# A change to a kernel

A Trainium2 kernel in raw Bass. Each change is traced through the code before it is run; then its result is given, and at the end why.

## The inputs

From the reference program:

~~~python
D_MODEL = 1024
BATCH = 1
SEQ = 256
DEPTH = 1
N_MEM = 256
EPS = 1e-6
MLSTM_HEADS = 4
MLSTM_HEAD_DIM = D_MODEL // MLSTM_HEADS
MLSTM_DIM = MLSTM_HEADS * MLSTM_HEAD_DIM
MLSTM_CHUNK = 128
CONV_WIDTH = 4
SGU_GROUPS = 8
SGU_GROUP_DIM = D_MODEL // SGU_GROUPS
SGU_DIM = SGU_GROUPS * SGU_GROUP_DIM
SGU_CHUNK = 128
N_BRANCH = 2
IN_WIDTHS = (2 * MLSTM_DIM, MLSTM_DIM, MLSTM_DIM, MLSTM_HEADS, MLSTM_HEADS, SGU_DIM, SGU_DIM, N_BRANCH * D_MODEL)
IN_DIM = sum(IN_WIDTHS)
SPLIT_POINTS = tuple(int(s) for s in np.cumsum(IN_WIDTHS)[:-1])
XATTN_HEADS = 4
XATTN_HEAD_DIM = D_MODEL // XATTN_HEADS
XATTN_DIM = XATTN_HEADS * XATTN_HEAD_DIM
MOE_GROUPS = 4
EXPERTS_PER_GROUP = 8
N_EXPERTS = MOE_GROUPS * EXPERTS_PER_GROUP
MOE_TOPK = 2
EXPERT_FF = D_MODEL // 2
MOE_BLOCK = 128
GRID_W = 64
CTX_LEN = 256
D_HYENA = 512
HYENA_ORDER = 2
FILTER_EMB = 33
FILTER_WIDTH = 64
FILTER_TARGET = 1e-2
FAST_DECAY_PCT = 0.3
SLOW_DECAY_PCT = 1.5
N_HEADS = 4
HEAD_DIM = 64
def setup_inputs(seed=0):
    out = dict(first_inputs(seed))
    for name, value in second_inputs(seed + 1).items():
        if name != "x":
            out[name + "_2"] = value
    return out
def setup_inputs(seed=0):
    import zlib
    import numpy as np
    out = dict(_drawn_inputs(seed))
    spreads = {}
    factors = {'norm_mix_g': 3.42,
     'b_gate': 8.0,
     'conv_b': 48.899,
     'mh_norm_g': 4.691,
     'sgu_norm_g': 5.064,
     'b_s': 4.104,
     'norm_x_g': 7.07,
     'norm_mem_g': 8.0,
     'b_rg': 64.0,
     'b_re': 37.744,
     'norm_f_g': 8.532,
     'b_ada_2': 3.325,
     'g_mix_post_2': 34.407,
     'g_ffn_pre_2': 2.725,
     'g_ffn_post_2': 36.074,
     'hy_conv_b_2': 28.69,
     'hy_f_b1_2': 18.183,
     'hy_f_b2_2': 19.125,
     'hy_f_b3_2': 4.639,
     'hy_f_freq_2': 25.343,
     'lambda_q1_2': 3.177,
     'lambda_k1_2': 170.824,
     'att_subln_g_2': 39.624,
     'norm_moe_g': 8.0,
     'w_rg': 3.051,
     'w_re': 3.004,
     'w1': 2.82,
     'g_mix_pre_2': 2.772,
     'hy_f_w1_2': 3.161,
     'hy_f_w2_2': 2.89,
     'hy_f_w3_2': 3.025,
     'lambda_q2_2': 8.0,
     'lambda_k2_2': 64.0}
    for name, (base, spread) in spreads.items():
        noise = np.random.default_rng([zlib.crc32(name.encode()), seed]).standard_normal(out[name].shape)
        drawn = base * np.exp(spread * noise) if base else spread * noise
        out[name] = __import__('jax').numpy.asarray(drawn.astype(out[name].dtype))
    for name, factor in factors.items():
        out[name] = (out[name] * factor).astype(out[name].dtype)
    return out
~~~

## The kernel

This version passes the check below. Parts that the changes do not touch are left out, as marked.

~~~python
from collections import deque
from contextlib import ExitStack
import concourse.bass as bass
from concourse import mybir
ALU = mybir.AluOpType
ACT = mybir.ActivationFunctionType
AX_X = mybir.AxisListType.X
F32 = mybir.dt.float32
F32R = mybir.dt.float32r
I32 = mybir.dt.int32
P = 128
D = 1024
# ... lines 13 to 43 left out
    for name, rows in sheet:
# ... lines 45 to 56 left out
        add(name, (lambda u, k=view.shape[1], n=view.shape[2]: u[:, 0:k * n].rearrange("p (k n) -> p k n", k=k), view))
# ... lines 58 to 81 left out
    before = len(units)
# ... lines 83 to 102 left out
def two_blocks(nc, w, out):
# ... lines 104 to 119 left out
    with ExitStack() as ctx:
        def sb(name, shape, dt=F32):
            return ctx.enter_context(nc.sbuf_tensor(name, shape, dt))
        def sem(name):
            return ctx.enter_context(nc.semaphore(name))
# ... lines 125 to 132 left out
        rows = sb("rows", [P, 4, D])
        ident = sb("ident", [P, P])
        ones = sb("ones", [P, P])
        before = sb("before", [P, P])
# ... lines 137 to 139 left out
        eps = sb("eps", [P, 1])
# ... lines 141 to 145 left out
        msq = sb("msq", [P, 24, 2])
# ... lines 147 to 160 left out
        PS = [ctx.enter_context(nc.psum_tensor(f"bank{b}", [P, 512], F32)) for b in range(8)]
# ... lines 162 to 220 left out
        hat1 = tiles(5120, NT, D)
# ... lines 222 to 252 left out
        EARLY = 2
        hidden_tok = tiles(4096, 2 * EARLY, 256)
# ... lines 255 to 265 left out
        part_read = sem("part_read")
        high_ready, low_ready = sem("high_ready"), sem("low_ready")
        act_high, act_low = sem("act_high"), sem("act_low")
        hidden_high, hidden_low = sem("hidden_high"), sem("hidden_low")
        early_high, early_low = sem("early_high"), sem("early_low")
        bank_free = [sem(f"bank_free{b}") for b in range(8)]
        unit_loaded = [sem(f"unit_loaded{r}") for r in range(R + 1)]
        first_piece = [sem(f"first_piece{q}") for q in range(4)]
        act_chain, dve_chain, pool_chain = sem("act_chain"), sem("dve_chain"), sem("pool_chain")
# ... lines 275 to 281 stand in the diff
            s[name] = sem(name)
        def moe_sems(tag):
            m = {n: sem(f"{tag}_{n}") for n in (
                "sel", "gate", "gathered", "gated", "upped", "turned", "down", "scattered",
                "xg", "gt", "h13", "sil", "hid", "y0", "y1", "low0", "low1", "acc")}
            m["loaded"] = [sem(f"{tag}_loaded{r}") for r in range(R + 1)]
            return m
        moe = moe_sems("moe")
        block = ctx.enter_context(nc.Block())
# ... lines 291 to 310 left out
        def chained(eng, chain):
            count = {}
            def did(ins, on=None, hold=True):
                which, value = on if isinstance(on, tuple) else (chain if on is None else on, None)
                ins.then_inc(which, 1)
                if value is None:
                    value = count[id(which)] = count.get(id(which), 0) + 1
                if hold:
                    eng.wait_ge(which, value)
            return did
        JOB = {}
# ... lines 322 to 324 left out
        def full(eng, name):
            b, n = JOB[name]
            eng.wait_ge(bank_full[b], n + 1)
            return PS[b]
        def emptied(eng, *names):
            for name in names:
                b, n = JOB[name]
# ... lines 332 to 334 left out
        def free(name):
            return bank_free[JOB[name][0]], JOB[name][1] + 1
        @block.tensor
        def _(pe):
# ... lines 339 to 341 left out
            def take(name, bank=None):
                b = jobs[0] % 8 if bank is None else bank
                if bank is None:
                    jobs[0] += 1
                n = uses[b]
                JOB[name] = (b, n)
                uses[b] += 1
                if n:
                    pe.wait_ge(bank_free[b], n)
                return PS[b]
            def give(name, mm):
                mm.then_inc(bank_full[JOB[name][0]], 1)
                given.append(JOB[name])
# ... lines 355 to 368 left out
            def quarter_at(name, q):
                return max(n for n, entry in enumerate(SPLIT) if entry[:2] == (name, q))
# ... lines 371 to 408 left out
            def split_quarter(name, q, acts, jobs, kn=KD, banks=None):
                if q == 0:
                    for n, (job, _) in enumerate(jobs):
                        take(job, None if banks is None else banks[n])
                quarter_ready(name, q)
                wts = weights(name, q, kn)
                for job, places in jobs:
                    mm = three_terms(PS[JOB[job][0]], places, q, acts, wts, kn)
# ... lines 417 to 431 left out
            def halves_split(n):
                def arrived(q):
                    if q in (0, 2):
                        pe.wait_ge(act_low, n - 2 + q)
# ... lines 436 to 441 left out
            def turn(names, src, hats=None, tiles_of=range(NT)):
                for t in tiles_of:
                    if hats is not None:
                        pe.wait_ge(s["norm_hat"], hats + t + 1)
                    for g in range(src.shape[2] // 512):
                        turn_block(names[2 * t + g], src, t, g)
# ... lines 448 to 503 left out
            pe.wait_ge(s["gate_rows"], 3)
# ... lines 505 to 548 left out
            for j in range(4):
                if j == 0:
                    pe.wait_ge(act_low, 8)
# ... lines 552 to 585 left out
            pe.wait_ge(s["filt_in"], 16 * 6)
# ... lines 587 to 599 left out
            pe.wait_ge(s["filt_sin"], 1)
# ... lines 601 to 614 left out
            pe.wait_ge(s["filt_sin"], 2)
            pe.wait_ge(s["hid_ones"], 1)
            pe.wait_ge(s["fw3_in"], 48)
# ... lines 618 to 629 left out
            def heads_out(q):
                pe.wait_ge(act_low, 21 + q)
# ... lines 632 to 671 left out
            def spectrum(n, bank=None):
                o, part, f = n // 4, n // 2 % 2, n % 2
                pe.wait_ge(s["hF_ready"], o + 1)
# ... lines 675 to 811 left out
            pe.wait_ge(act_low, 28)
# ... lines 813 to 830 left out
            def half_of_features(q):
                if q in (0, 2):
                    pe.wait_ge(act_low, 30 + q)
# ... lines 834 to 844 left out
            def filler(name, *qs):
                tag = {"p3": "p3", "p5": "p5", "p6": "gg0", "p7": "gg1", "p8": "gg2", "p9": "gg3"}[name]
                for q in qs:
                    split_quarter(name, q, hT_parts, token_jobs(tag), banks=(6, 7))
            def bank(name):
                while jobs[0] % 8 in (6, 7):
                    jobs[0] += 1
                return take(name)
            def transformed(o):
# ... lines 854 to 858 left out
                for part, tab in enumerate((fcos, fsin)):
# ... lines 860 to 906 left out
            def dscores(n):
                h, t = divmod(n, NT)
                for i in range(2):
                    ps = take(f"ds{n}{i}", 2 * (n % 2) + i)
                    give(f"ds{n}{i}", pe.matmul(ps[:], qT4[64 * i:64 * i + 64, h, t * P:(t + 1) * P], kT4[64 * i:64 * i + 64, h, :],
                                                start=True, stop=True))
            def turned_weights(n):
                pe.wait_ge(s["a_ready"], n + 1)
                ps = take(f"aT{n}", 4)
# ... lines 916 to 918 left out
            def attended(n):
                emptied(pe, f"aT{n}")
                ps = take(f"do{n}", 5)
# ... lines 922 to 943 left out
            pe.wait_ge(act_low, 34)
            def heads_turned(q):
                if q == 3:
                    pe.wait_ge(s["On_ready"], 8)
                    for t in range(NT):
                        ps = take(f"oT{t}")
# ... lines 950 to 955 left out
            pe.wait_ge(act_low, 36)
            wide = wide_jobs("atto")
            for job, _ in wide[0:2]:
                take(job)
            for q in range(4):
                quarter_ready("attup", q)
                for job, places in wide[0:2]:
                    mm = three_terms(PS[JOB[job][0]], places, q, oT_parts, weights("attup", q, 4), 4)
                    if q == 3:
                        give(job, mm)
            for job, places in wide[2:4]:
                take(job)
                for q in range(4):
                    mm = three_terms(PS[JOB[job][0]], places, q, oT_parts, weights("attup", q, 4), 4)
# ... lines 970 to 973 left out
                    if job == wide[3][0] and q == 1:
                        pe.wait_ge(s["comb2_ready"], 2)
                        turn([f"c2T{i}" for i in range(4)], comb2, tiles_of=(0,))
                if job == wide[2][0]:
                    give(job, mm)
            def mixed_out(t, j, q, terms):
                return three_terms(PS[JOB[f"mo{j}_{t}"][0]], [(0, 512, t, 0)], q, comb2T_parts, weights(f"mo{j}", q, KD), KD, terms)
            for j in range(2):
                take(f"mo{j}_0")
                for q in range(4):
                    quarter_high(f"mo{j}", q)
                    if j == 0 and q in (0, 2):
                        pe.wait_ge(act_low, 37 + q // 2)
# ... lines 987 to 1007 stand in the diff
                take(f"gut{j}_0")
                for q in range(4):
                    quarter_high(f"gu{j}", q)
# ... lines 1011 to 1017 stand in the diff
                    mm = first_units(0, q, j, LOW_WEIGHTS)
                give(f"gut{j}_0", mm)
                take(f"gut{j}_1")
                for q in range(4):
                    if j == 0 and q in (0, 2):
                        pe.wait_ge(act_low, 43 + q // 2)
                    mm = first_units(1, q, j, TERMS)
                    if q == 3:
                        give(f"gut{j}_1", mm)
                    quarter_read(f"gu{j}", q, mm, q == 3)
            def hidden_turned(j):
                emptied(pe, f"gut{j}_0", f"gut{j}_1")
                ps = take(f"guT{j}")
# ... lines 1031 to 1034 left out
            for j in range(EARLY, FC // 2):
                if EARLY < j <= 2 * EARLY:
                    hidden_turned(j - EARLY - 1)
                split_product(f"gu{j}", ff_parts, [(f"{nm}{j}", [(c * N, N, None, 256 * i + c * P) for c in range(2)])
                                                   for i, nm in enumerate(("gate", "up"))])
            accs = [[take(f"dn{half}_{t}") for half in range(2)] for t in range(NT)]
            def down_chunk(f, t, half):
                high, low = weights(f"dn{f // 4}", f % 4, 4)
                for n, (act_f, wts) in enumerate(((ff_high(f), high), (ff_high(f), low), (ff_low(f), high))):
# ... lines 1044 to 1046 left out
            for f in range(FC):
                if f < 2 * EARLY:
                    pe.wait_ge(early_low, f // 2 + 1)
                else:
                    pe.wait_ge(hidden_low, f // 2 + 1 - EARLY)
# ... lines 1052 to 1070 left out
        def _(dve):
            did = chained(dve, dve_chain)
            inverses, lows, act_lows = [0], [0], [0]
            def split_low(count=4):
                for _ in range(count):
                    n = lows[0]
                    lows[0] += 1
                    if lows[0] == POOL_LOWS[0]:
                        lows[0] += len(POOL_LOWS)
                    if n < len(SPLIT):
                        src, low, high = quarter(n)
                        dve.wait_ge(high_ready, n + 1)
                        dve.tensor_tensor(low, src, high, ALU.subtract).then_inc(low_ready, 1)
            def split_activations(parts, plain=actT, which=range(4)):
                for i in which:
                    act_lows[0] += 1
                    dve.wait_ge(act_high, act_lows[0])
                    dve.tensor_tensor(eighth(i, parts[1]), eighth(i, plain), eighth(i, parts[0]), ALU.subtract).then_inc(act_low, 1)
            def split_banks(names, parts, places, k=4):
                for name, place in zip(names, places):
# ... lines 1091 to 1095 left out
                    dve.sem_inc(act_low, 1)
            def inverse_rms():
                n = inverses[0]
                inverses[0] += 1
                dve.wait_ge(s["norm_rms"], n + 1)
                did(dve.reciprocal(msq[:, n, 1:2], msq[:, n, 0:1]))
                return msq[:, n, 1:2]
            def hat(dst, src, tiles_of=range(NT), by_place=False):
                for t in tiles_of:
                    inv = inverse_rms()
                    if by_place:
                        did(dve.tensor_scalar(dst[:, t, :].rearrange("p (k q) -> p k q", k=KD),
                                              src[:, t, :].rearrange("p (q k) -> p k q", k=KD), inv, None, ALU.mult), s["norm_hat"])
                    else:
                        did(dve.tensor_scalar(dst[:, t, :], src[:, t, :], inv, None, ALU.mult), s["norm_hat"])
            def turned_by_gain(names, dst, gain, which=range(4)):
                for i in which:
# ... lines 1113 to 1115 left out
                    did(dve.tensor_tensor(dst[:, 4 * g:4 * g + 4, t * P:(t + 1) * P], ps[:].rearrange("p (k n) -> p k n", k=4),
                                          gain[:, 4 * g:4 * g + 4].unsqueeze(2).broadcast_to([P, 4, P]), ALU.mult),
                        free(name), hold=False)
# ... lines 1119 to 1130 left out
            did(dve.tensor_copy(cols1[:], PS[JOB["sheet1"][0]][:, 0:S1_ROWS]), free("sheet1"))
# ... lines 1132 to 1141 left out
            def convolve(j):
                name = f"qk{j // 2}_{j % 2}"
                ps = full(dve, name)
                for sh in range(4):
                    for i in range(2):
                        c = 2 * j + i
                        src, dst = ps[:, i * N:(i + 1) * N], qkT[:, c, :]
                        if sh == 0:
                            did(dve.tensor_scalar(dst, src, cw[:, 3, c:c + 1], cb[:, c:c + 1], ALU.mult, ALU.add), hold=(i == 1))
                        else:
                            did(dve.scalar_tensor_tensor(out=dst[:, sh:N], in0=src[:, 0:N - sh], scalar=cw[:, 3 - sh, c:c + 1],
                                                         in1=dst[:, sh:N], op0=ALU.mult, op1=ALU.add),
                                free(name) if i == 1 and sh == 3 else None, hold=(i == 1))
            for j in range(5):
                convolve(j)
            irow, t1, t2 = rows[0:H, 3, 0:N], rows[0:H, 3, N:2 * N], rows[0:H, 3, 2 * N:3 * N]
# ... lines 1158 to 1162 left out
            did(dve.scalar_tensor_tensor(out=lrow, in0=t1, scalar=-1.0, in1=t1, op0=ALU.mult, op1=ALU.min), s["if_ready"])
# ... lines 1164 to 1168 left out
            did(dve.tensor_tensor(irow, irow, t1, ALU.subtract), s["gate_rows"])
            did(dve.tensor_tensor_scan(lrow, irow, irow, 0.0, ALU.max, ALU.max))
            did(dve.tensor_scalar(t2, lrow, -1.0, None, ALU.mult), s["gate_rows"])
            did(dve.tensor_tensor(t1, t1, lrow, ALU.add), s["gate_rows"])
# ... lines 1173 to 1212 left out
            def ada(j):
                name = f"adaB{j}"
                ps = full(dve, name)
                if j in (4, 5, 10, 11):
                    row = rows[:, 1 if j < 6 else 2, (j % 2) * 512:(j % 2 + 1) * 512]
# ... lines 1218 to 1222 left out
            dve.wait_ge(s["h_rms"], 1)
# ... lines 1224 to 1233 left out
            for t in range(NT):
                inv = inverse_rms()
# ... lines 1236 to 1310 left out
            dve.wait_ge(s["filt_in"], 16 * 6)
# ... lines 1312 to 1320 left out
            dve.wait_ge(s["lam_in"], 16 * 5)
            for i in range(2):
                did(dve.tensor_tensor(lam[:, 2 * i, :], lam[:, 2 * i, :], lam[:, 2 * i + 1, :], ALU.mult))
                did(dve.tensor_reduce(stat[:, 58 + i:59 + i], lam[:, 2 * i, :], AX_X, ALU.add), s["lam_dot"])
# ... lines 1325 to 1338 left out
            dve.wait_ge(s["lam_exp"], 1)
# ... lines 1340 to 1346 left out
            dve.wait_ge(s["fw3_in"], 48)
# ... lines 1348 to 1355 left out
                did(dve.scalar_tensor_tensor(out=bwd, in0=bwd, scalar=-2.0, in1=fwd, op0=ALU.mult, op1=ALU.add), s["hF_ready"])
# ... lines 1357 to 1489 left out
            def xg(n, half):
# ... lines 1491 to 1493 left out
                dve.tensor_tensor(xgT[:, 4 * half:4 * half + 4].rearrange("p k b c -> p k (b c)"),
                                  PS[half][:].rearrange("p (k c) -> p k c", k=KD // 2), g8, ALU.mult).then_inc(moe["xg"], 1)
# ... lines 1496 to 1506 left out
            def acc(n):
                for half in range(2):
                    for t in range(NT):
# ... lines 1510 to 1512 left out
                        dve.tensor_tensor(xs, xs, PS[6 + t][:], ALU.add).then_inc(moe["acc"], 1)
# ... lines 1514 to 1551 left out
            for t in range(NT):
                inv = inverse_rms()
# ... lines 1554 to 1562 left out
            def rotate(v, tiles_of=range(NT)):
                for t in tiles_of:
# ... lines 1565 to 1568 left out
                    for hf in range(2):
                        for r in range(2):
                            sn = rope[:, 1, t, r * 32 + hf * 16:r * 32 + hf * 16 + 16].unsqueeze(1).broadcast_to([P, 8, 16])
                            did(dve.tensor_tensor(b4[:, r::2, hf, :], a4[:, r::2, 1 - hf, :], sn, ALU.mult), hold=(hf == 1 and r == 1))
# ... lines 1573 to 1576 left out
            def convolve3(j):
                name = f"hy{j // 2}_{j % 2}"
                ps = full(dve, name)
                for i in range(2):
                    c = 2 * j + i
                    src, dst = ps[:, i * N:(i + 1) * N], uT[:, c, :]
                    did(dve.tensor_scalar(dst, src, hw[:, 1, c:c + 1], hb[:, c:c + 1], ALU.mult, ALU.add))
                    did(dve.scalar_tensor_tensor(out=dst[:, 1:N], in0=src[:, 0:N - 1], scalar=hw[:, 0, c:c + 1], in1=dst[:, 1:N],
                                                 op0=ALU.mult, op1=ALU.add))
                    did(dve.scalar_tensor_tensor(out=dst[:, 0:N - 1], in0=src[:, 1:N], scalar=hw[:, 2, c:c + 1], in1=dst[:, 0:N - 1],
# ... lines 1587 to 1602 left out
            def filtered(o):
                hr, hi = spectra[:, :, o, 0, :], spectra[:, :, o, 1, :]
                for f in range(2):
                    ur = full(dve, f"U{o}0{f}")
                    did(dve.tensor_tensor(Yre[:, f, :], ur[:], hr[:, f, :], ALU.mult), hold=False)
                    did(dve.tensor_tensor(Yim[:, f, :], ur[:], hi[:, f, :], ALU.mult), free(f"U{o}0{f}"), hold=False)
# ... lines 1609 to 1614 left out
            def gated_on(o):
                for t in range(NT):
# ... lines 1617 to 1619 left out
                    did(dve.tensor_tensor(Ytmp[:, t, :], src, rows[:, 3, o * 512:(o + 1) * 512], ALU.mult))
# ... lines 1621 to 1632 left out
            def tile_places(k):
                return [(slice(None), slice(0, 4), slice(t * P, (t + 1) * P)) for t in range(NT)]
# ... lines 1635 to 1639 left out
            def maxima(n):
                top, below, sums, mixing, inverse = columns(n)
                for i in range(2):
                    ps = full(dve, f"ds{n}{i}")
                    did(dve.tensor_reduce(top[:, i:i + 1], ps[:], AX_X, ALU.max), hold=(i == 1))
                did(dve.tensor_scalar(below, top, -0.125, None, ALU.mult), s["dmax"])
            def differ(n):
                top, below, sums, mixing, inverse = columns(n)
                dve.wait_ge(s["dexp"], 2 * (n + 1))
                did(dve.reciprocal(inverse, sums))
                did(dve.scalar_tensor_tensor(out=mixing, in0=inverse[:, 1:2], scalar=sums[:, 0:1], in1=stat[:, 63:64], op0=ALU.mult, op1=ALU.mult))
# ... lines 1651 to 1696 left out
                    g = G2[:, t, D + half * 512:D + (half + 1) * 512]
                    c = comb2[:, t, half * 512:(half + 1) * 512]
                    did(dve.tensor_tensor(g, g, ps[:], ALU.mult), free(nm))
                    did(dve.tensor_tensor(c, g, G2[:, t, half * 512:(half + 1) * 512], ALU.add), s["comb2_ready"])
            def eighths(t):
                return [(slice(None), slice(4 * g, 4 * g + 4), slice(t * P, (t + 1) * P)) for g in range(2)]
            filtered_gated(0)
            combined(0)
# ... lines 1705 to 1721 stand in the diff
            hat(hat1, x, (0,))
            split_low(1)
            turned_modulated(fT, ff_plain, 2, 16, 0, (0,))
            split_activations(ff_parts, ff_plain, (0, 1))
            post("mo", 1, 1, mixed)
            split_low(1)
            hat(hat1, x, (1,))
            split_low(1)
            turned_modulated(fT, ff_plain, 2, 16, 0, (2,))
            split_activations(ff_parts, ff_plain, (2, 3))
            split_low()
            def first_hidden(j, t):
                name = f"gut{j}_{t}"
                dve.wait_ge(s["gut_silu"], NT * j + t + 1)
                did(dve.tensor_tensor(hidden_tok[:, 2 * j + t, :], ffs[:, t, 256 * j:256 * (j + 1)], PS[JOB[name][0]][:, 256:512], ALU.mult),
                    free(name), hold=False)
            for j in range(EARLY):
# ... lines 1739 to 1742 left out
            did(dve.tensor_tensor(rows[:, 2, :], rows[:, 2, :], rows[:, 3, :], ALU.mult))
            def hidden_lows(j):
                dve.wait_ge(hidden_high, 2 * (j + 1 - EARLY))
# ... lines 1746 to 1748 left out
            def early_lows(j):
# ... lines 1750 to 1754 left out
                dve.sem_inc(early_low, 1)
            for j in range(EARLY, FC // 2):
# ... lines 1757 to 1761 left out
                if j > EARLY:
                    hidden_lows(j - 1)
                if EARLY < j <= 2 * EARLY:
                    early_lows(j - EARLY - 1)
# ... lines 1766 to 1771 left out
        def _(act):
            did = chained(act, act_chain)
            norms, highs = [0], [0]
            def split_high(count=4):
                for _ in range(count):
                    n = highs[0]
                    highs[0] += 1
                    if n < len(SPLIT):
                        src, low, high = quarter(n)
                        name, q, place, before_it = SPLIT[n]
                        if SLOT[name] == 0:
                            act.wait_ge(first_piece[q], 16)
                        elif q == 0:
                            i = SLOT[name]
                            act.wait_ge(unit_loaded[AT[i]], 16 * PARTS_UP_TO[i])
                        if before_it == "hT":
                            act.wait_ge(*UNIT_END[SLOT["hT"]])
                        elif before_it is not None:
                            act.wait_ge(*PART_END[before_it])
                        act.activation(high, src, ACT.Copy).then_inc(high_ready, 1)
# ... lines 1792 to 1799 left out
            def rms(src, dst, tiles_of=range(NT)):
                for t in tiles_of:
                    n = norms[0]
                    norms[0] += 1
                    did(act.activation(dst[:, t, :], src[:, t, :], ACT.Square, accum_out=msq[:, n, 0:1]))
                    did(act.activation(msq[:, n, 0:1], msq[:, n, 0:1], ACT.Sqrt, scale=1.0 / src.shape[2], bias=eps[:, 0:1]), s["norm_rms"])
            def rms_of_banks(tag, t, junk):
                n = norms[0]
                norms[0] += 1
# ... lines 1809 to 1817 stand in the diff
                if name == "conv_w":
                    src = src.rearrange("w (r p) -> (w r) p", p=P)
                else:
                    src = src.rearrange("(r p) -> r p", p=P)
                act.dma_start(sheet[o:o + n, :], src).then_inc(s["sheet1_in"], 16)
            act.wait_ge(s["consts"], 9)
            did(act.activation(msq[:, 23, 0:1], eps[:, 0:1], ACT.Sqrt))
            for t in range(NT):
                act.wait_ge(s[f"x{t}_in"], 16)
# ... lines 1827 to 1834 left out
            for i, nm in enumerate(("c_2", "c_ctx_2")):
                o, k = S1[nm]
                did(act.activation(scT[:, :, i], cols1[:, o:o + k], ACT.Silu), s["silu_c"])
            lrow = rows[0:H, 3, 3 * N:4 * N]
            def silu(j):
                emptied(act, f"qk{j // 2}_{j % 2}")
                did(act.activation(qkT[:, 2 * j:2 * j + 2, :], qkT[:, 2 * j:2 * j + 2, :], ACT.Silu), s["qk_ready"], hold=False)
# ... lines 1842 to 1853 left out
            act.wait_ge(s["if_ready"], 1)
            did(act.activation(lrow, lrow, ACT.Exp))
            did(act.activation(lrow, lrow, ACT.Ln, bias=ones[0:H, 0:1]), s["decay_cols"])
# ... lines 1857 to 1870 left out
            did(act.activation(stat[:, 24:32], stat[:, 16:24], ACT.Exp, scale=-1.0), s["decay_cols"])
            def decay_weights(h):
                emptied(act, f"mrow{h}")
                did(act.activation(E[:, 0:256], E[:, 0:256], ACT.Exp, bias=stat[:, 8 + h:9 + h]), s["E_ready"], hold=False)
                did(act.activation(E[:, 256:384], E[:, 256:384], ACT.Exp, bias=stat[:, 12 + h:13 + h]), s["E_ready"], hold=False)
            def gated(j, kind, dst, func):
                for t in range(NT):
                    nm = f"{kind}{j}_{t}"
                    ps = full(act, nm)
                    did(act.activation(dst[:, t, j * 512:(j + 1) * 512], ps[:], func), free(nm))
# ... lines 1881 to 1900 left out
            for h in range(H):
                for t in range(NT):
                    did(act.activation(G[:, 0, 0:DH], hq[:, h, t, :], ACT.Square, accum_out=stat[:, 32 + h * NT + t:33 + h * NT + t]))
            split_high(2)
            did(act.activation(stat[:, 32:40], stat[:, 32:40], ACT.Sqrt, scale=1.0 / DH, bias=eps[:, 0:1]), s["h_rms"])
# ... lines 1906 to 1908 left out
            act.wait_ge(s["mem_in"], 16)
            rms(memhat, tiles(12288, NT, D))
            for j in range(4):
                if j in (0, 1):
                    split_high(4 - 2 * j)
                for t in range(NT):
                    emptied(act, f"g{j}_{t}")
                    g = G[:, t, j * 512:(j + 1) * 512]
                    did(act.activation(g, g, ACT.Sigmoid), s["G_ready"], hold=False)
            def ada(j):
# ... lines 1919 to 1921 left out
                did(act.activation(ada_parts(j), ps[:], ACT.Copy), free(f"adaA{j}"), hold=False)
# ... lines 1923 to 1931 left out
            def values(j, tiles_of=range(NT)):
                for t in tiles_of:
# ... lines 1934 to 1938 left out
            eighth_places = [(slice(None), slice(4 * g, 4 * g + 4), slice(t * P, (t + 1) * P)) for t in range(NT) for g in range(2)]
# ... lines 1940 to 1946 left out
            did(act.activation(hid1, hid1, ACT.Sin), s["filt_sin"])
            split_high()
            act.wait_ge(s["filt_arg"], 2)
            did(act.activation(hid1, hid1, ACT.Sin), s["filt_sin"])
# ... lines 1951 to 1960 left out
            act.wait_ge(s["lam_dot"], 2)
# ... lines 1962 to 1968 left out
            def exponentials(h):
# ... lines 1970 to 1974 left out
                for t in range(NT):
                    did(act.activation(pXs[h % 2][:, t, :], ps[:, t * N:(t + 1) * N], ACT.Exp, scale=DH ** -0.5, bias=stat[:, o + 2 + t:o + 3 + t],
                                       accum_out=stat[:, o + 4 + t:o + 5 + t]), s["xexp"])
                act.sem_inc(free(f"xs{h}")[0], 1)
# ... lines 1979 to 2012 left out
            def gt(n):
# ... lines 2014 to 2017 left out
                act.activation(selT, PS[1][:, 0:N], ACT.Copy).then_inc(moe["gt"], 1)
            def h(n, j):
                reach(act, moe["upped"], 2 * n + j + 1)
                reach(act, moe["turned"], 2 * n)
                act.activation(h13[:, j, :].rearrange("p (k q) -> p k q", k=KF),
                               PS[2][:].rearrange("p (q k) -> p k q", k=KF), ACT.Copy).then_inc(moe["h13"], 1)
            def sil(n, j):
                reach(act, moe["turned"], 2 * n + j + 1)
                reach(act, moe["hid"], 2 * n + j)
                act.activation(silT[:, j], PS[3][:].rearrange("p (k a c) -> p k a c", k=KF, a=2)[:, :, 0, :], ACT.Silu)\
                   .then_inc(moe["sil"], 1)
            def high(n, half):
# ... lines 2030 to 2032 left out
                act.activation(yB[0][:, half * 512:(half + 1) * 512], PS[4 + half][:], ACT.Copy, scale=slot_gate)\
# ... lines 2034 to 2058 left out
            for t in range(NT):
                act.wait_ge(s["x_new"], t + 1)
# ... lines 2061 to 2064 left out
            def evicted(tag, dst, first=0):
                for t in range(NT):
                    name = f"{tag}_{t}"
                    ps = full(act, name)
                    did(act.activation(dst[:, first + t, :], ps[:], ACT.Copy), free(name), hold=False)
# ... lines 2070 to 2074 left out
            for t in range(NT):
                for i in (1, 2):
                    ps = full(act, f"utok{t}{i}")
                    did(act.activation(UT[:, t, i * 512:(i + 1) * 512], ps[:], ACT.Copy), free(f"utok{t}{i}"), hold=False)
# ... lines 2079 to 2082 left out
            def tile_places(k):
                return [(slice(None), slice(0, 4), slice(t * P, (t + 1) * P)) for t in range(NT)]
            split_banks(["zT0", "zT1"], zT_parts, tile_places(4))
            full(act, "qT1")
            for t in range(NT):
                ps = full(act, f"qT{t}")
                did(act.activation(qT4[:, :, t * P:(t + 1) * P], ps[:].rearrange("p (h n) -> p h n", h=H), ACT.Copy), free(f"qT{t}"), hold=False)
            split_high(2)
            full(act, "kT3")
            for t in range(4):
                ps = full(act, f"kT{t}")
                did(act.activation(kT4[:, :, t * P:(t + 1) * P], ps[:].rearrange("p (h n) -> p h n", h=H), ACT.Copy), free(f"kT{t}"), hold=False)
            def gate_columns(j):
                act.wait_ge(s["Y_ready"], 8)
                for t in range(NT):
                    nm = f"gg{j}_{t}"
                    ps = full(act, nm)
                    did(act.activation(G2[:, t, j * 512:(j + 1) * 512], ps[:], ACT.Copy), free(nm), hold=False)
            gate_columns(0)
            def exponentials(n):
# ... lines 2103 to 2106 left out
                for i in range(2):
                    nm = f"ds{n}{i}"
                    ps = full(act, nm)
                    did(act.activation(P12[:, n % 2, i, :], ps[:], ACT.Exp, scale=0.125, bias=stat[:, o + 2 + i:o + 3 + i],
                                       accum_out=stat[:, o + 4 + i:o + 5 + i]), s["dexp"])
                    act.sem_inc(free(nm)[0], 1)
            exponentials(0)
            for n in range(H * NT):
# ... lines 2115 to 2122 left out
                did(act.activation(aT[:, n % 2], ps[:].rearrange("p (k n) -> p k n", k=4), ACT.Copy), free(f"aT{n}"), hold=False)
            split_high(3)
            act.wait_ge(s["O_clamped"], 1)
            for n in range(H * NT):
                h, t = divmod(n, NT)
                o = Oc[:, t, h * DV:(h + 1) * DV]
                did(act.activation(o, o, ACT.Square, scale=OSCALE, accum_out=stat[:, 32 + n:33 + n]), s["O_rms"] if n == 7 else None)
            split_high(2)
            act.wait_ge(s["O_ms"], 1)
            did(act.activation(stat[:, 32:40], stat[:, 32:40], ACT.Sqrt), s["O_rms"])
            gate_columns(3)
            split_high(3)
            def gates(t):
                for half in range(2):
                    emptied(act, f"gg{2 * half}_{t}", f"gg{2 * half + 1}_{t}")
                    g = G2[:, t, half * D:(half + 1) * D]
                    did(act.activation(g, g, ACT.Sigmoid), s["G2_ready"], hold=False)
# ... lines 2140 to 2143 left out
            did(act.activation(stat[:, 58:59], eps[:, 0:1], ACT.Sqrt))
            split_high()
            def eighths(t):
                return [(slice(None), slice(4 * g, 4 * g + 4), slice(t * P, (t + 1) * P)) for g in range(2)]
            split_banks(["c2T0", "c2T1"], comb2T_parts, eighths(0))
            split_high()
            split_banks(["c2T2", "c2T3"], comb2T_parts, eighths(1))
            fT = [f"fT{i}" for i in range(4)]
            def modulated(names, dst, n):
                t, g = divmod(n, 2)
                ps = full(act, names[n])
                for j in range(4):
                    k = 4 * g + j
# ... lines 2157 to 2172 stand in the diff
                ps = full(act, f"gut{j}_{t}")
                did(act.activation(ffs[:, t, 256 * j:256 * (j + 1)], ps[:, 0:256], ACT.Silu), s["gut_silu"], hold=False)
            for j in range(EARLY):
                for t in range(NT):
                    first_silu(j, t)
                split_high()
            def hidden_highs(j):
                emptied(act, f"up{j}")
                for f in (2 * j, 2 * j + 1):
# ... lines 2182 to 2186 left out
            for j in range(EARLY, FC // 2):
                split_high()
                ps = full(act, f"gate{j}")
                if j < 2 * EARLY:
                    emptied(act, *[f"gut{i}_{j - EARLY}" for i in range(EARLY)])
# ... lines 2192 to 2194 left out
                if j > EARLY:
                    hidden_highs(j - 1)
                if EARLY < j <= 2 * EARLY:
                    early_highs(j - EARLY - 1)
# ... lines 2199 to 2204 left out
        def _(pool):
            did = chained(pool, pool_chain)
            pool.memset(eps[:], EPS).then_inc(s["consts"], 1)
# ... lines 2208 to 2226 left out
            pool.dma_start(rows[:, 0, :], w["mh_norm_g"].broadcast_to([P, D])).then_inc(s["rows1_in"], 16)
            pool.dma_start(rows[:, 1, :], w["sgu_norm_g"].broadcast_to([P, D])).then_inc(s["rows1_in"], 16)
# ... lines 2229 to 2249 left out
            for i in range(2):
                pool.dma_start(rows[:, 2 + i, :], w["b_gate"][:, i * D:(i + 1) * D].broadcast_to([P, D])).then_inc(s["rowsp_in"], 16)
            for t in range(NT):
                full(pool, f"num{H - 1}{t}")
            pool.dma_start(memhat, w["mem"][0].rearrange("(t p) n -> p t n", p=P)).then_inc(s["mem_in"], 16)
            did(pool.memset(work[64:65, 384:640], 1.0), s["hid_ones"])
            pool.dma_start(featT, w["feat"]).then_inc(s["filt_in"], 16)
            pool.dma_start(fw1, w["hy_f_w1_2"][0]).then_inc(s["filt_in"], 16)
            pool.dma_start(fw2, w["hy_f_w2_2"][0]).then_inc(s["filt_in"], 16)
            for i, nm in enumerate(("hy_f_b1_2", "hy_f_b2_2", "hy_f_freq_2")):
                pool.dma_start(fcol[:, i:i + 1], w[nm][0].rearrange("(p a) -> p a", a=1)).then_inc(s["filt_in"], 16)
# ... lines 2261 to 2266 left out
            pool.dma_start(rows[:, 0, :], w["norm_f_g"].rearrange("(a n) -> a n", a=1).broadcast_to([P, D])).then_inc(s["rows2_in"], 16)
            pool.dma_start(rows[:, 1, :], w["b_ada_2"][:, 2 * D:3 * D].broadcast_to([P, D])).then_inc(s["rows2_in"], 16)
            pool.dma_start(rows[:, 2, :], w["b_ada_2"][:, 5 * D:6 * D].broadcast_to([P, D])).then_inc(s["rows2_in"], 16)
            pool.dma_start(rows[:, 3, :], w["g_mix_post_2"].broadcast_to([P, D])).then_inc(s["rows2_in"], 16)
            for i, nm in enumerate(("lambda_q1_2", "lambda_k1_2", "lambda_q2_2", "lambda_k2_2")):
                pool.dma_start(lam[:, i, :], w[nm].broadcast_to([P, 64])).then_inc(s["lam_in"], 16)
            pool.dma_start(subg[:], w["att_subln_g_2"].broadcast_to([P, DV])).then_inc(s["lam_in"], 16)
# ... lines 2274 to 2276 left out
            pool.dma_start(fw3[0:64, :], w["hy_f_w3_2"][0]).then_inc(s["fw3_in"], 16)
            pool.dma_start(fw3[64:65, :], w["hy_f_b3_2"]).then_inc(s["fw3_in"], 16)
            pool.dma_start(decay, w["decay"].rearrange("(t p) n -> p t n", p=P)).then_inc(s["fw3_in"], 16)
# ... lines 2280 to 2285 left out
            pool.dma_start(rows[:, 3, :], w["hy_bias_2"].rearrange("a o n -> a (o n)").broadcast_to([P, D])).then_inc(s["rowsh_in"], 16)
# ... lines 2287 to 2289 left out
            pool.dma_start(rows[:, 3, :], w["g_ffn_post_2"].broadcast_to([P, D])).then_inc(s["rowsh_in"], 16)
        @block.sync
        def _(sp):
# ... lines 2293 to 2344 left out
            for t in range(NT):
                for half in range(2):
                    c = slice(half * 512, (half + 1) * 512)
                    sp.wait_ge(s["x_new"], 6 + 2 * t + half + 1)
# ... lines 2349 to 2356 left out
def shape_tables():
# ... lines 2358 to 2370 left out
    inv = (10000.0 ** (-np.arange(16, dtype=f4) / f4(16))).astype(f4)
# ... lines 2372 to 2390 left out
~~~

## The check

Each version is built for the chip and then run in the instruction-level simulator with its race detector on. The run must end, and the outputs must be finite and agree with the reference within bounds. A version can fail by a data race, a semaphore race, a deadlock, NaN or inf, wrong values, a read of memory that it has not written, or a refusal by the build. The simulator fills memory that was never written with NaN and refuses most reads of bytes that still belong to an earlier tile.

## Change 1, to the kernel above

~~~diff
--- before.py
+++ after.py
@@ -275,7 +275,7 @@
         s = {}
         for name in ("E_ready G_ready O_rms On_ready SVn_ready Y_ready Z_ready a_ready choice_ready "
                      "comb2_ready comb_ready consts count_ready gmoe_in ctx_in decay_cols dexp dmax down filt_arg "
-                     "filt_in hid_ones fw3_in filt_sin gate_rows hF_ready h_rms if_ready lam_dot lam_exp lam_in mem_in "
+                     "filt_in squared hid_ones fw3_in filt_sin gate_rows hF_ready h_rms if_ready lam_dot lam_exp lam_in mem_in "
                      "misc_in norm_hat norm_rms out_stored p_ready qk_ready order_ready pick_ready G2_ready O_ms O_clamped rope_done rope_in "
                      "route_exp route_in rows1_in rows2_in rows_g rowsh_in rowsp_in sheet1_in sheet2_in silu_c "
                      "gut_silu dft_in pool_low upped wroute_in x0_in x1_in x_new xexp xmax ").split():
@@ -987,21 +987,27 @@
                     mixed_out(0, j, q, HIGH_WEIGHTS)
             pe.wait_ge(s["comb2_ready"], 4)
             turn([f"c2T{i}" for i in range(4)], comb2, tiles_of=(1,))
-            for j in range(2):
+            def low_terms(j):
                 for q in range(4):
                     quarter_low(f"mo{j}", q)
                     mm = mixed_out(0, j, q, LOW_WEIGHTS)
                 give(f"mo{j}_0", mm)
-            pe.wait_ge(act_low, 40)
-            for j in range(2):
-                take(f"mo{j}_1")
-                for q in range(4):
+            def second_tile(j, *qs):
+                for q in qs:
                     mm = mixed_out(1, j, q, TERMS)
                     if q == 3:
                         give(f"mo{j}_1", mm)
                     quarter_read(f"mo{j}", q, mm, q == 3)
-                    if j == 1 and q == 1:
-                        turn([f"fT{i}" for i in range(4)], hat1, hats=12, tiles_of=(0,))
+            low_terms(0)
+            pe.wait_ge(act_low, 40)
+            take("mo0_1")
+            second_tile(0, 0, 1)
+            low_terms(1)
+            second_tile(0, 2, 3)
+            take("mo1_1")
+            second_tile(1, 0, 1)
+            turn([f"fT{i}" for i in range(4)], hat1, hats=12, tiles_of=(0,))
+            second_tile(1, 2, 3)
             def first_units(t, q, j, terms):
                 return three_terms(PS[JOB[f"gut{j}_{t}"][0]], [(0, 512, t, 0)], q, ff_parts, weights(f"gu{j}", q, KD), KD, terms)
             for j in range(EARLY):
@@ -1011,7 +1017,8 @@
                     if j == 0 and q in (0, 2):
                         pe.wait_ge(act_low, 41 + q // 2)
                     first_units(0, q, j, HIGH_WEIGHTS)
-            turn([f"fT{i}" for i in range(4)], hat1, hats=12, tiles_of=(1,))
+                    if j == EARLY - 1 and q == 2:
+                        turn([f"fT{i}" for i in range(4)], hat1, hats=12, tiles_of=(1,))
             for j in range(EARLY):
                 for q in range(4):
                     quarter_low(f"gu{j}", q)
@@ -1705,17 +1712,21 @@
             filtered_gated(1)
             split_banks(["c2T0", "c2T1"], comb2T_parts, eighths(0))
             combined(1)
-            split_low(2)
+            split_low(4)
             split_banks(["c2T2", "c2T3"], comb2T_parts, eighths(1))
-            split_low(6)
+            split_low(4)
+            squares = [0]
             def post(tag, t, row, dst):
+                halves = [slice(half * 512, (half + 1) * 512) for half in range(2)]
+                for half, c in enumerate(halves):
+                    squares[0] += 1
+                    dve.wait_ge(s["squared"], squares[0])
+                    did(dve.tensor_tensor(dst[:, t, c], full(dve, f"{tag}{half}_{t}")[:], rows[:, row, c], ALU.mult))
                 inv = inverse_rms()
-                for half in range(2):
-                    name = f"{tag}{half}_{t}"
-                    c = slice(half * 512, (half + 1) * 512)
-                    did(dve.scalar_tensor_tensor(out=dst[:, t, c], in0=PS[JOB[name][0]][:], scalar=inv, in1=rows[:, row, c],
-                                                 op0=ALU.mult, op1=ALU.mult), free(name))
-                    did(dve.tensor_tensor(x[:, t, c], x[:, t, c], dst[:, t, c], ALU.add), s["x_new"], hold=False)
+                for half, c in enumerate(halves):
+                    dve.sem_inc(free(f"{tag}{half}_{t}")[0], 1)
+                    did(dve.scalar_tensor_tensor(out=x[:, t, c], in0=dst[:, t, c], scalar=inv, in1=x[:, t, c],
+                                                 op0=ALU.mult, op1=ALU.add), s["x_new"], hold=False)
             fT = [f"fT{i}" for i in range(4)]
             post("mo", 0, 1, mixed)
             split_low(1)
@@ -1809,9 +1820,11 @@
                 sums = stat[:, 2 * t:2 * t + 2]
                 for half in range(2):
                     ps = full(act, f"{tag}{half}_{t}")
-                    did(act.activation(junk[:, t, half * 512:(half + 1) * 512], ps[:], ACT.Square, accum_out=sums[:, half:half + 1]))
-                did(act.activation(msq[:, n, 0:1], sums[:, 0:1], ACT.Identity, bias=sums[:, 1:2]))
-                did(act.activation(msq[:, n, 0:1], msq[:, n, 0:1], ACT.Sqrt, scale=1.0 / D, bias=eps[:, 0:1]), s["norm_rms"])
+                    did(act.activation(junk[:, t, half * 512:(half + 1) * 512], ps[:], ACT.Square, accum_out=sums[:, half:half + 1]),
+                        s["squared"])
+                    if half == 0:
+                        did(act.activation(sums[:, 0:1], sums[:, 0:1], ACT.Identity, scale=1.0 / D, bias=eps[:, 0:1]))
+                did(act.activation(msq[:, n, 0:1], sums[:, 1:2], ACT.Sqrt, scale=1.0 / D, bias=sums[:, 0:1]), s["norm_rms"])
             for name, n in SHEET1:
                 o = S1[name][0]
                 src = w[name] if name == "c_ctx_2" else w[name][0]
@@ -2157,16 +2170,18 @@
                     did(act.activation(dst[:, k, t * P:(t + 1) * P], ps[:, j * P:(j + 1) * P], ACT.Identity,
                                        scale=gsc[:, 2, k:k + 1], bias=adaT[:, 16 + k, 0:1]), free(names[n]) if j == 3 else None, hold=False)
             rms_of_banks("mo", 0, hat1)
-            split_high(2)
+            split_high(1)
             act.wait_ge(s["x_new"], 4)
             rms(x, hat1, (0,))
-            split_high(4)
+            split_high(2)
             modulated(fT, ff_plain, 1)
             split_activations(fT, ff_parts, ff_plain, (0, 1))
+            split_high(1)
             rms_of_banks("mo", 1, hat1)
             split_high(2)
             act.wait_ge(s["x_new"], 6)
             rms(x, hat1, (1,))
+            split_high(2)
             modulated(fT, ff_plain, 3)
             split_activations(fT, ff_parts, ff_plain, (2, 3))
             def first_silu(j, t):
~~~

### Trace

1. The diff, in order.
   - (a) Name list: new semaphore `squared`.
   - (b) PE, mo part: the low terms of mo1_0 move behind quarters 0 and 1 of mo0_1. This touches banks mo*_0, mo*_1, fT0/1 and the part reads.
   - (c) PE, gu part: the turn of hat1 tile 1 moves from after the j loop to after j=1, q=2.
   - (d) DVE: `split_low(2)`/`split_low(6)` becomes 4/4.
   - (e) DVE `post`: the product bank*row now comes before the inverse rms. The bank release becomes `sem_inc`, and the residual add absorbs `inv`.
   - (f) ACT `rms_of_banks`: squares signal `squared`. The sum of the two halves is folded into scale and bias of the Sqrt.
   - (g) ACT: split_high counts 2,4,2 become 1,2,1,2,2.

2. Semaphore `squared`. Is it created, and counted alike on both sides? `s[name] = sem(name)` creates it. ACT increments it once per half through `did(..., s["squared"])`, so mo tile 0 gives 1,2 and mo tile 1 gives 3,4. DVE's `squares = [0]` is kept outside `post`, so it waits for 1,2, then 3,4, then 5 and up for the last posts. Only ACT increments it, in its own program order, and `hold` makes ACT wait for each value. One value has one source, so no other increment can meet the wait. The call sites of the last posts are left out; `x_new` is awaited by SP at 7 to 10, which fits two more posts.

3. The bank reads. DVE's `tensor_tensor(dst[:, t, c], full(...)[:], rows...)` reads bank mo0_0 while ACT may square mo1_0. Can both engines be on one bank? DVE starts half 0 only after `squared` 1, which the Square of half 0 posts on completion. Half 1 likewise waits for 2. ACT never returns to those banks: the Identity and Sqrt touch only `sums`, `msq` and `eps`. The Trainium skill on PSUM wants separation by bank, and that holds. Operands: one PSUM input and one SBUF input, output in SBUF, which is legal.

4. Bank release. `free(name)` was posted by the stt; now `dve.sem_inc(free(...)[0], 1)` is executed by the sequencer. Can it fire while the product still reads the bank? The skill warns that sequencer increments do not follow completion. Here each product is `did(...)` with `hold=True`, so `eng.wait_ge(dve_chain, value)` passes before the increment. ACT's read is covered by `squared`. The increment is still one per use. `did` with a tuple takes its value from `free` rather than from its counter, so no later hold value on `bank_free` shifts.

5. The new add: `out=x, in0=dst, scalar=inv, in1=x`. `dst` was written by held products; `inv` by the held reciprocal in `inverse_rms`. x = x + (ps*row)*inv equals the earlier x + (ps*inv)*row up to rounding. In-place on identical elements. `x_new` goes up once per half: with ACT's `wait_ge(x_new, 4)` and 6, mo tile 0 gives 3,4 and tile 1 gives 5,6. `hat` reads x only after a `norm_rms` that ACT posts behind `x_new`, so `hold=False` is safe.

6. The folded statistics. Half 0: the Square is held, then Identity turns `sums[:,0]` into s0/D + eps, in place and held. Half 1 writes `sums[:,1]`. Sqrt gives sqrt(s1/D + s0/D + eps), which is the old value. The bias column is ready, since that `did` holds. `msq[:, n, 0:1]` is written once before `norm_rms`. No stale read remains.

7. Does the earlier write of `dst` overrun something? If junk and dst shared bytes, half 0 of junk is complete before `squared`, and half 1 of dst waits for the second. For mo tile 0 the write may now precede the PE's mo1_0 low terms; those read comb2T parts and mo1 weights, both read again for mo1_1 after the old `post` could write. For the last posts, the placement of dst and the PE chunk order are left out.

8. PE bank order. Old takes: mo0_0, mo1_0, c2T2, c2T3, mo0_1, mo1_1, fT0, fT1, gut0_0, gut1_0, fT2, fT3. New: mo0_1, mo1_1, then fT0/1; gut1_0 is taken before q=0 of j=1, and fT2/3 follow at q=2. The order is identical, so with b for the first bank, gut0_0 still reuses b after mo0_0, and gut1_0 reuses b+1. The fT turn in the middle of gut1_0's group writes b+2 and b+3, so no `first_mm` clears the open group. The same holds for mo1_0's group, left open across mo0_1 in b+4.

9. PE low terms. `second_tile(0,0,1)` uses low mo0 weights: `low_terms(0)` has passed `quarter_low("mo0", q)` for all q. `second_tile(1,...)` comes after `low_terms(1)`. Quarter reads keep the order mo0 q0..3, mo1 q0..3. Each mo0 quarter is read by its low pass before `quarter_read`, and mo1's low pass precedes mo1's reads. `act_low` 40 still precedes every tile 1 use. mo0_0 and mo1_0 are each given after q=3.

10. Can DVE and PE block each other? PE waits for `act_low` 40 after the mo0 lows. DVE gives four lows, then split_banks c2T2/3. Those banks were turned before `low_terms(0)`, so DVE needs nothing later from PE there. mo1's lows come from the second `split_low(4)`, before `post`.

11. Can ACT's smaller counts starve DVE? Let A be the highs issued before `rms_of_banks("mo",0)`, L the lows before the first `split_low(4)`. DVE needs L+8 highs before `post`; ACT now gives A+1 before it waits for `x_new` 4 (formerly A+2). PE passes `quarter_high` for all eight mo quarters before it turns c2T2/3, and ACT passed `split_banks(["c2T2","c2T3"])` before that point, so A covers the end of mo. `full(mo1_0)` needs mo's lows, so L+8 reaches at least that end. If L+8 is exactly that end, A+1 suffices. The absolute counts are left out, so an offset of two cannot be excluded by print.

12. The rest under L+8 ≤ A. L+9 and L+10 need at most A+2; ACT reaches A+3 before `modulated(...,1)`. L+11 follows `post("mo",1)`, with ACT at A+4 before that rms and A+6 before `x_new` 6. L+12 needs A+4. L+16 needs A+8, reached before `modulated(...,3)`. The sum 8 is unchanged, and every prefix is at most the old one, so waits on slot reuse are no earlier.

13. The moved fT turn. PE waits for `norm_hat` 14 after gu1 q2, which needs high A+7 if A is the end of mo. ACT issues A+7 and A+8 after `rms(x, hat1, (1,))` and before `modulated(fT, ff_plain, 3)`. That rms needs `x_new` 6, from mo0_1/mo1_1, given by PE before gu. DVE's hat of tile 1 follows low L+11 only. No cycle forms. The gu1 q3 pass then runs with A+8 already issued.

14. Weighing. Synchronisation of the new `post`, the statistics and the bank order all close. The riskiest new access is the DVE read of a mo bank beside ACT's squares, closed by `dve.wait_ge(s["squared"], squares[0])`; its release is closed by the held product. What remains open is the high/low offset of step 11 and the dst placement of the last posts, both resting on unprinted lines with no sign of failure. The forecast is that the run ends with matching outputs.

Verdict before the run: it passes the check (chance of passing: 84 in 100).

### Result

The version passed the check. It also gave the right result on a Trainium2 chip.

## Why change 1 passed

A near version failed with a data race:

~~~text
PsumBankConflict: PSUM bank conflict (core 0): DVE READ(bank4) and the earlier Activation READ(bank4) both use PSUM bank 4, partitions 0-31, and nothing orders them: the earlier instruction is Activation instruction #539 and engine DVE is only synchronized with Activation instructions through #538.
Prior Instruction I-9493 : ACT Activation wait:S[bank_full4]>=36 out=[dt.float32@arena_set+5120:[[16384, 128], [1, 512]], dt.float32@stat_set:[[64, 128], [1, 1]]] in=[dt.float32@bank4_set:[[512, 128], [1, 512]], 0, 1, 0] func=ActivationFunctionType.Square  update:S[act_chain]++1
[cut]
~~~

From that version to this one:

~~~diff
--- before.py
+++ after.py
@@ -276,5 +276,5 @@
         for name in ("E_ready G_ready O_rms On_ready SVn_ready Y_ready Z_ready a_ready choice_ready "
                      "comb2_ready comb_ready consts count_ready gmoe_in ctx_in decay_cols dexp dmax down filt_arg "
-                     "filt_in hid_ones fw3_in filt_sin gate_rows hF_ready h_rms if_ready lam_dot lam_exp lam_in mem_in "
+                     "filt_in squared hid_ones fw3_in filt_sin gate_rows hF_ready h_rms if_ready lam_dot lam_exp lam_in mem_in "
                      "misc_in norm_hat norm_rms out_stored p_ready qk_ready order_ready pick_ready G2_ready O_ms O_clamped rope_done rope_in "
                      "route_exp route_in rows1_in rows2_in rows_g rowsh_in rowsp_in sheet1_in sheet2_in silu_c "
@@ -1716,7 +1716,10 @@
             split_banks(["c2T2", "c2T3"], comb2T_parts, eighths(1))
             split_low(4)
+            squares = [0]
             def post(tag, t, row, dst):
                 halves = [slice(half * 512, (half + 1) * 512) for half in range(2)]
                 for half, c in enumerate(halves):
+                    squares[0] += 1
+                    dve.wait_ge(s["squared"], squares[0])
                     did(dve.tensor_tensor(dst[:, t, c], full(dve, f"{tag}{half}_{t}")[:], rows[:, row, c], ALU.mult))
                 inv = inverse_rms()
@@ -1818,5 +1821,6 @@
                 for half in range(2):
                     ps = full(act, f"{tag}{half}_{t}")
-                    did(act.activation(junk[:, t, half * 512:(half + 1) * 512], ps[:], ACT.Square, accum_out=sums[:, half:half + 1]))
+                    did(act.activation(junk[:, t, half * 512:(half + 1) * 512], ps[:], ACT.Square, accum_out=sums[:, half:half + 1]),
+                        s["squared"])
                     if half == 0:
                         did(act.activation(sums[:, 0:1], sums[:, 0:1], ACT.Identity, scale=1.0 / D, bias=eps[:, 0:1]))
~~~

The easiest place to break was `post`. It now multiplies the PSUM bank by its row before `inverse_rms()`. In the old kernel the bank read came after `inverse_rms()`, whose `norm_rms` wait followed both of ACT's held Squares. That wait protected the read.

Now `dve.wait_ge(s["squared"], squares[0])` does, one value per half, posted by the Square that reads the same bank.

The near version lacked the semaphore, so only `full(...)` stood before the DVE product. `full` shows that PE has finished, and ACT's Square waits on that same bank_full semaphore. The message names the pair: a DVE read of bank4 and ACT instruction #539, I-9493, a Square updating only `act_chain`, with DVE synchronized only through #538. Its output at `arena_set+5120` fits the first half of `hat1`, tile 0, so the bank is likely that of `mo0_0`.

The deciding rule is in the message and in the Trainium skill's PSUM page: two engines on one bank and quadrant must be ordered, two reads included. The page reports error 1004 and mostly wrong data for colliding readers; the near version was not run on a chip.

Release is also safe: the product is held on `dve_chain` before `dve.sem_inc(free(...)[0], 1)`, and the `squared` wait covers ACT's read.

The trace in hindsight. The forecast was right. Step 3 decided it, and the near version's message confirms the hazard it closed; step 4 closed the release. Step 7 is false in "both read again for mo1_1": `second_tile` calls `mixed_out(1, ...)`, so mo1_1 reads tile 1 of comb2T, while mo1_0's low terms read tile 0; only the weights are read again. The bank order b to b+7 of step 8 and the high counts A+1, A+3, A+4, A+6, A+8 recount correctly. Step 11 rested on left-out absolute counts and did not mention the `POOL_LOWS` jump in `split_low`. The pass settles that offset, and the placement of dst in the last posts, for this simulated program; the chip run gave the right result.

To carry over. When a PSUM read moves ahead of a wait that also ordered it after another engine's read of the same bank, check that a wait that covers that other read now stands before it; the bank's full signal does not order two readers.
